# A change to a kernel

A Trainium2 kernel in Tile. Each change is traced through the code before it is run; then its result is given, and at the end why.

## The inputs

From the reference program:

~~~python
D_MODEL = 1024
BATCH = 1
SEQ = 512
DEPTH = 2
HEAD_DIM = 64
FOX_HEADS = 8
NSA_HEADS = 8
NSA_KV_HEADS = 2
NSA_GROUP = NSA_HEADS // NSA_KV_HEADS
CMP_BLOCK = 32
CMP_STRIDE = 16
CMP_HIDDEN = 4 * HEAD_DIM
SEL_BLOCK = 64
SEL_TOPK = 16
WINDOW = 512
Q_BLOCK = 128
ROPE_THETA = 500000.0
ROPE_DIM = HEAD_DIM // 4
D_FF = 4 * D_MODEL
RMS_EPS = 1e-6
FORGET_BIAS_INIT = 3.0
FORCE_SCORE = 1e6
NEG_BIG = -1e30
FOX_W = FOX_HEADS * HEAD_DIM
NSA_W = NSA_HEADS * HEAD_DIM
KV_W = NSA_KV_HEADS * HEAD_DIM
SPLITS = (FOX_W, FOX_W, FOX_W, FOX_HEADS, NSA_W, 6 * KV_W, 3 * NSA_HEADS, D_MODEL, D_MODEL)
D_IN = sum(SPLITS)
kernel_name = 'hybrid_fox_nsa_block'
_drawn_inputs = setup_inputs
def setup_inputs(seed: int = 0) -> dict:
    key = jax.random.key(seed)
    ks = jax.random.split(key, 17)
    f32 = jnp.float32
    nrm = lambda k, shape, fan_in: jax.random.normal(k, shape, f32) * fan_in ** -0.5
    return {
        'x': jax.random.normal(ks[0], (BATCH, SEQ, D_MODEL), f32),
        'norm_mix': 1.0 + 0.02 * jax.random.normal(ks[1], (DEPTH, D_MODEL), f32),
        'w_in': nrm(ks[2], (DEPTH, D_MODEL, D_IN), D_MODEL),
        'b_forget': FORGET_BIAS_INIT + 0.1 * jax.random.normal(ks[3], (DEPTH, FOX_HEADS), f32),
        'cmp_pos': 0.02 * jax.random.normal(ks[4], (DEPTH, 2, CMP_BLOCK, HEAD_DIM), f32),
        'cmp_w1': nrm(ks[5], (DEPTH, 2, CMP_BLOCK * HEAD_DIM, CMP_HIDDEN), CMP_BLOCK * HEAD_DIM),
        'cmp_b1': 0.02 * jax.random.normal(ks[6], (DEPTH, 2, CMP_HIDDEN), f32),
        'cmp_w2': nrm(ks[7], (DEPTH, 2, CMP_HIDDEN, HEAD_DIM), CMP_HIDDEN),
        'cmp_b2': 0.02 * jax.random.normal(ks[8], (DEPTH, 2, HEAD_DIM), f32),
        'w_o_fox': nrm(ks[9], (DEPTH, FOX_W, D_MODEL), FOX_W),
        'w_o_nsa': nrm(ks[10], (DEPTH, NSA_W, D_MODEL), NSA_W),
        'w_out': nrm(ks[11], (DEPTH, D_MODEL, D_MODEL), D_MODEL),
        'norm_mlp': 1.0 + 0.02 * jax.random.normal(ks[12], (DEPTH, D_MODEL), f32),
        'w_up': nrm(ks[13], (DEPTH, D_MODEL, D_FF), D_MODEL),
        'w_down': 0.5 * nrm(ks[14], (DEPTH, D_FF, D_MODEL), D_FF),
        'norm_final': 1.0 + 0.02 * jax.random.normal(ks[15], (D_MODEL,), f32),
    }
def setup_inputs(seed=0):
    import zlib
    import numpy as np
    out = dict(_drawn_inputs(seed))
    spreads = {}
    factors = {'norm_mix': 6.233,
     'b_forget': 3.511,
     'cmp_pos': 8.0,
     'cmp_b1': 8.0,
     'cmp_b2': 7.141,
     'norm_mlp': 3.565,
     'norm_final': 2.855}
    for name, (base, spread) in spreads.items():
        noise = np.random.default_rng([zlib.crc32(name.encode()), seed]).standard_normal(out[name].shape)
        drawn = base * np.exp(spread * noise) if base else spread * noise
        out[name] = __import__('jax').numpy.asarray(drawn.astype(out[name].dtype))
    for name, factor in factors.items():
        out[name] = (out[name] * factor).astype(out[name].dtype)
    return out
~~~

## The kernel

This version passes the check below. Parts that the changes do not touch are left out, as marked.

~~~python
from collections import deque
from contextlib import ExitStack
import numpy as np
import concourse.bacc as bacc
import concourse.bass as bass
import concourse.tile as tile
from concourse import mybir
from concourse.bass_utils import run_bass_kernel_spmd
F32 = mybir.dt.float32
F32R = mybir.dt.float32r
AF = mybir.ActivationFunctionType
OP = mybir.AluOpType
AX = mybir.AxisListType
L = 2
D = 1024
T = 512
KT = D // 128
NB = T // 128
# ... lines 19 to 44 left out
def constants():
# ... lines 46 to 55 left out
    t["cmask"] = np.where(ok, 0.0, NEG).astype(np.float32).reshape(128, 128)
    t["rowv"] = (q >= 31).astype(np.float32)
    cc, cs = rope_tables(np.arange(32) * 16 + 31)
    t["ccmp"] = np.concatenate([cc, cc], axis=1)
    t["scmp"] = np.concatenate([cs, cs], axis=1)
    return t
def col_blocks(w):
    k, m = w.shape
    return np.ascontiguousarray(w.reshape(k // 128, 128, m // 128, 128).transpose(2, 1, 0, 3))
def row_chunks(w):
    return np.ascontiguousarray(w.reshape(4, 2, 128, w.shape[1]).transpose(0, 2, 1, 3))
# ... lines 67 to 73 stand in the diff
        for p in range(4):
            order += [C_KA + 128 * p, C_QA + 128 * p]
        order += [C_KC, C_VC, C_KS, C_KW] + [C_QB + 128 * p for p in range(4)]
        order += [C_GA + 128 * m for m in range(8)] + [C_GB + 128 * m for m in range(8)]
        cols = np.concatenate([np.arange(c, c + 128) for c in order])
        wb.append(col_blocks(w[:, cols]))
        wva.append(row_chunks(w[:, C_VA:C_VA + 512]))
        g2 = np.concatenate([w[:, C_VS:C_VS + 128], w[:, C_VW:C_VW + 128],
                             w[:, C_F:C_F + 8], w[:, C_G:C_G + 24]], axis=1)
        wg2.append(row_chunks(g2))
        both = []
        for name in ("w_o_fox", "w_o_nsa"):
            b = col_blocks(a[name][l])
            both.append(b.reshape(4, 2, 128, 4 * 128).transpose(0, 2, 1, 3))
# ... lines 88 to 96 stand in the diff
        s["b2k"] = np.tile(a["cmp_b2"][l, 0], 2)[:, None]
        for n, i in (("pos_k", 0), ("pos_v", 1)):
            s[n] = a["cmp_pos"][l, i].reshape(16, 2, 64).transpose(1, 2, 0).reshape(128, 16)
        k2 = a["cmp_w2"][l, 0].reshape(2, 128, 64).transpose(1, 0, 2)
        s["w2k"] = np.concatenate([k2, k2], axis=2).reshape(128, 256)
        s["w2v"] = a["cmp_w2"][l, 1].reshape(2, 128, 64).transpose(1, 0, 2).reshape(128, 128)
        s["bf"] = np.broadcast_to(a["b_forget"][l], (128, 8))
        s["b2v"] = np.broadcast_to(a["cmp_b2"][l, 1], (128, 64))
# ... lines 105 to 112 stand in the diff
    d["gain"] = np.ascontiguousarray(np.stack(gains).reshape(5 * 8, 128).T, dtype=np.float32)
    cq, sq = rope_tables(np.arange(T))
    d["rope"] = np.ascontiguousarray(np.stack([cq, sq], axis=1))
    return d
def run(*gens):
    for g in gens:
        for _ in g:
            pass
class Body:
    def __init__(self, ctx, tc, nc, a):
        self.tc, self.nc, self.a = tc, nc, a
        P = lambda name, bufs, **kw: ctx.enter_context(tc.tile_pool(name=name, bufs=bufs, **kw))
        self.cp = P("cp", 1)
        self.sb = P("sb", 1)
# ... lines 127 to 139 stand in the diff
            self.nc.sync.dma_start(raw[:, :n], src)
            self.loaded.append((raw, src, n))
    def convert(self):
        nc = self.nc
        if not self.loaded:
            self.fetch()
        if not self.loaded:
            return
        raw, src, n = self.loaded.popleft()
        if self.spots:
            h, lo = self.spots.popleft()
        else:
            h = self.t("wh", [128, 1024], F32R)
            lo = self.t("wl", [128, 1024], F32R)
        nc.scalar.copy(h[:, :n], raw[:, :n])
        nc.vector.tensor_tensor(lo[:, :n], raw[:, :n], h[:, :n].bitcast(F32), op=OP.subtract)
        self.split.append((h, lo, src, n))
        self.fetch()
    def weights(self, src, n=1024):
        if not self.split:
            self.convert()
        h, lo, s, m = self.split.popleft()
        assert str(s) == str(src) and m == n, (s, src, n)
        return h, lo
    def ahead(self):
        if not self.split:
            self.convert()
    spots = ()
    raws = deque()
    def gemm(self, ps, w, k0, xs, ks=8, start=True, stop=True):
        h, lo = w
        mm = self.nc.tensor.matmul
        for i in range(ks):
            xh, xl = xs[i]
            c = slice((k0 + i) * 128, (k0 + i + 1) * 128)
            mm(ps, h[:, c], xh, start=start and i == 0, stop=False)
            mm(ps, h[:, c], xl, start=False, stop=False)
            mm(ps, lo[:, c], xh, start=False, stop=stop and i == ks - 1)
            if i == self.LEAD:
                self.ahead()
            if i % 2 == 1:
                yield
    LEAD = 1
    def block(self, src, xs, done, tag="mm"):
        w = self.weights(src)
        ps = self.p(tag)
        yield from self.gemm(ps, w, 0, xs)
        done(ps)
    def make_u(self, x, g, k):
        nc = self.nc
        h = self.t("uh", [128, T], F32R)
        lo = self.t("ul", [128, T], F32R)
        nc.scalar.activation(h, x, AF.Copy, scale=g[:, k:k + 1])
        nc.vector.scalar_tensor_tensor(lo, x, g[:, k:k + 1], h.bitcast(F32), op0=OP.mult, op1=OP.subtract)
        return h, lo
    def sumsq(self, x, acc, last=False):
# ... lines 196 to 208 left out
        (nc.vector if last else nc.gpsimd).tensor_tensor(o, s, acc[0], op=OP.add)
# ... lines 210 to 212 left out
    def rstd(self, acc, tags=("O", "O"), wait=iter(()), exp=True, copy=True):
        nc = self.nc
        n = acc[0].shape[-1] // 128
        ps = self.p(tags[0])
# ... lines 217 to 230 left out
        for _ in range(2):
            next(wait, None)
        ps = self.p(tags[1])[:, :128 * n]
# ... lines 234 to 238 left out
        R = self.t("r", [128, T], name="R")[:, :128 * n]
        nc.scalar.copy(R, ps)
        return R, rc
    def token_proj(self, srcs, n, banks, u):
        mm = self.nc.tensor.matmul
        for c in range(4):
            first = len(srcs[c]) == 2
            parts = []
            for j in range(2):
                if len(u) <= 2 * c + j:
                    self.first_u(u, 2 * c + j)
                if first:
                    h, lo = self.weights(srcs[c][j], n)
                    parts.append((h[:, :n], lo[:, :n]))
            if not first:
                h, lo = self.weights(srcs[c][0], 2 * n)
# ... lines 255 to 257 left out
            for j in range(2):
                uh, ul = u[2 * c + j]
                h, lo = parts[j]
                first, last = c == 0 and j == 0, c == 3 and j == 1
# ... lines 262 to 269 left out
    def roped(self, ps):
        nc = self.nc
        sh = self.t("tmp", [128, T])
# ... lines 273 to 276 left out
        nc.vector.tensor_tensor(o, o, sh, op=OP.add)
# ... lines 278 to 282 left out
    def hilo(self, x, scale):
        nc = self.nc
        hl = self.t("hl", [128, 2, T], F32R)
# ... lines 286 to 288 left out
    def k_pair(self, x, fox=None):
        hl = self.hilo(x, 1.0)
# ... lines 291 to 299 left out
    def q_pair(self, x, fox=False):
        hl = self.hilo(x, 0.125)
# ... lines 302 to 347 left out
    def transposes(self, u):
# ... lines 349 to 351 left out
        for g in range(3):
            ps = self.p("PT")
            if g < 2:
                todo = [(i, g) for i in range(g, NB)]
            else:
                todo = [(3, 3), (2, 2), (3, 2)]
# ... lines 358 to 361 left out
            lo = self.t("t2", [128, T], F32R, name="ptl")
# ... lines 363 to 366 left out
    def values(self, u):
# ... lines 368 to 373 left out
        last = u.get("last", True)
        todo = [(0, 0, 0, 512), (1, 1, 0, 384), (2, 2, 128, 256), (3, 2, 0, 128)]
# ... lines 376 to 389 left out
    def out_pair(self, o):
        nc = self.nc
        h = self.t("oh", [128, T], F32R)
        lo = self.t("ol", [128, T], F32R)
# ... lines 394 to 420 left out
    def compress(self, kc, vc, small, l):
        nc, a = self.nc, self.a
        A = []
        for x, pos in ((kc, "pos_k"), (vc, "pos_v")):
            t = [self.t("t2", [128, 8, 2, 32], name="ca") for _ in range(2)]
            v = x.rearrange("p (n j r) -> p r j n", j=8, r=2)
            for half in range(2):
# ... lines 428 to 430 left out
                for h in range(2):
                    for r in range(2):
                        copy = nc.scalar.copy if half else nc.vector.tensor_copy
# ... lines 434 to 438 left out
        def load(c):
            for i in range(2 if c < 8 else 0):
                raw = self.t(("oh", "ol")[i], [128, T], name="w1")
                nc.sync.dma_start(raw, a["w1"][l, i, c].rearrange("p j m -> p (j m)"))
                loaded.append(raw)
# ... lines 444 to 473 left out
        nc.scalar.activation(x3, x3, AF.Tanh, scale=float(np.sqrt(2.0 / np.pi)))
        G = self.t("tmp", [128, 4, 64], name="G")
        nc.vector.scalar_tensor_tensor(G, x3, 1.0, g, op0=OP.add, op1=OP.mult)
        G = G.rearrange("p (c i) n -> p c i n", c=2)
# ... lines 478 to 483 left out
        ps = self.p("S")
# ... lines 485 to 494 left out
        sh = self.t("tmp", [128, 64])
# ... lines 496 to 511 left out
    def cmp_probs(self, hk, q2):
# ... lines 513 to 522 left out
        for b in range(NB):
            sl = slice(b * 128, (b + 1) * 128)
# ... lines 525 to 546 left out
        for b in range(NB):
            sl = slice(b * 128, (b + 1) * 128)
# ... lines 549 to 560 left out
    def setup(self):
# ... lines 562 to 569 left out
        self.kcz = self.cp.tile([128, 2, 2, 224], F32R, name="kcz")
        nc.gpsimd.memset(self.kcz.bitcast(F32), 0.0)
        self.vz = self.cp.tile([128, 2, 2, 128], F32R, name="vz")
        nc.gpsimd.memset(self.vz.bitcast(F32), 0.0)
    def forget(self, z):
        nc = self.nc
        f = [self.t("s32", [128, 32], name="f") for _ in range(5)]
        e, s, s2, p, m = f
        nc.vector.scalar_tensor_tensor(e, z, -1.0, z, op0=OP.mult, op1=OP.min)
        nc.scalar.activation(e, e, AF.Exp)
        nc.vector.tensor_scalar(s, e, 2.0, None, op0=OP.add)
        nc.vector.reciprocal(s, s)
        nc.vector.tensor_mul(s, s, e)
        nc.vector.tensor_mul(s2, s, s)
        nc.vector.tensor_scalar(p, s2, 1.0 / 15, None, op0=OP.mult)
        for c in (13, 11, 9, 7, 5, 3):
            nc.vector.scalar_tensor_tensor(p, p, 1.0 / c, s2, op0=OP.add, op1=OP.mult)
        nc.vector.scalar_tensor_tensor(p, p, 1.0, s, op0=OP.add, op1=OP.mult)
        nc.vector.tensor_scalar(m, z, 0.0, None, op0=OP.min)
        nc.vector.scalar_tensor_tensor(p, p, 2.0, m, op0=OP.mult, op1=OP.subtract)
        ps = self.p("S")
        for b in range(NB):
            lg = p[:, b * 8:(b + 1) * 8]
            s = slice(b * 128, (b + 1) * 128)
# ... lines 594 to 596 left out
        nc.scalar.copy(self.CC[0:8], ps[:8])
        nc.vector.tensor_sub(self.CC[32:40], ps[:8], self.CC[0:8].bitcast(F32))
    BUFS.update(th=1, s32=5, gates=1, z=1)
    def bank(self):
        return self.p(self.turn_tag())
    def turn_tag(self):
        self.turn += 1
        return ("mm", "S", "PT", "O")[self.turn % 4]
    turn = -1
    def order(self, l):
        a = self.a
        flat = lambda ap: ap.rearrange("p k c -> p (k c)")
        wb = [flat(a["wb"][l, i]) for i in range(32)]
        for c in range(4):
            s = a["wva"][l, c]
            if l == 0 and c == 0:
                yield from ((s[:, j], 512) for j in range(2))
            else:
                yield flat(s), 1024
        yield from ((flat(a["wg2"][l, c]), 576) for c in range(4))
        for i in (0, 1, 2, 3, 8, 9, 4, 5, 6, 7, 10, 12, 13, 11):
            yield wb[i], 1024
        wo = [[flat(a["wo"][l, f, m]) for m in range(4)] for f in range(2)]
        for m in range(8):
            yield wb[16 + m], 1024
            if m % 2 == 1:
                yield wo[0][m // 2], 1024
            if m in (1, 3):
                yield wb[14 + m // 2], 1024
        yield from ((wb[24 + m], 1024) for m in range(8))
# ... lines 627 to 634 stand in the diff
        va = [self.p(t) for t in ("S", "S", "PT", "PT")]
        src = [[a["wva"][l, c].rearrange("p j m -> p (j m)")] for c in range(4)]
        if l == 0:
            src[0] = [a["wva"][l, 0][:, j] for j in range(2)]
        g = self.token_proj(src, 512, va, u)
        for _ in range(6 if l else 8):
            next(g)
        self.R, self.rc = R, rc = self.rstd(self.acc, ("O", "O"), wait=g)
        run(g)
        small = self.small
        g2 = [self.p(t) for t in ("mm", "mm", "O", "O")]
        g = self.token_proj([[a["wg2"][l, c].rearrange("p j m -> p (j m)")] for c in range(4)], 288, g2, u)
        VF = []
        for b in range(NB):
            v = self.t("va", [128, 8, 128], F32R, name="vf")
            pv = va[b].rearrange("p (h d) -> p h d", h=8)
            nc.scalar.activation(v[:, :, :64], pv, AF.Copy, scale=rc[:, b:b + 1])
            nc.vector.scalar_tensor_tensor(v[:, :, 64:], pv, rc[:, b:b + 1], v[:, :, :64].bitcast(F32),
                                           op0=OP.mult, op1=OP.subtract)
            VF.append(v)
        run(g)
# ... lines 656 to 658 left out
        rch = self.t("s4", [128, NB], name="rch")
        nc.vector.tensor_scalar(rch, rc, 0.5, None, op0=OP.mult)
        for b in range(NB):
            pv = g2[b][:, :256].rearrange("p (h d) -> p h d", h=4)
            r = rc[:, b:b + 1]
            nc.vector.scalar_tensor_tensor(z[:, b], g2[b][:, 256:264], r, small[:, OFF["bf"]:OFF["bf"] + 8],
                                           op0=OP.mult, op1=OP.add)
            nc.scalar.activation(th[:, b], g2[b][:, 264:288], AF.Tanh, scale=rch[:, b:b + 1])
            nc.scalar.activation(VN[:, b, :, :64], pv, AF.Copy, scale=r)
            nc.vector.scalar_tensor_tensor(VN[:, b, :, 64:], pv, r, VN[:, b, :, :64].bitcast(F32),
                                           op0=OP.mult, op1=OP.subtract)
        self.gates = gt = self.t("gates", [128, NB, 3, 8])
        nc.vector.tensor_scalar(gt, th.rearrange("p b (h c) -> p b c h", c=3), 0.5, 0.5, op0=OP.mult, op1=OP.add)
        for b in range(NB):
            nc.vector.tensor_scalar(gt[:, b, 0], gt[:, b, 0], self.const("rowv")[:, b:b + 1], None, op0=OP.mult)
        self.CRS = self.t("crs", [128, 2, T])
        nc.sync.dma_start(self.CRS, a["rope"])
        for i in range(2):
            nc.gpsimd.tensor_tensor(self.CRS[:, i], self.CRS[:, i], R, op=OP.mult)
        self.forget(z.rearrange("p b h -> p (b h)"))
        st = {}
        def proj(i, key, fn, tag="mm"):
            def done(ps):
                st[key] = fn(ps)
            return self.block(wb[i], u, done, tag)
        def fox_unit(h):
            p, e = divmod(h, 2)
            un = dict(q=lambda: st["qa", p][0][:, e], qx=lambda: st["qa", p][1][e], k=lambda: st["ka", p][:, e], O=[None],
                      ready=lambda: ("qa", p) in st and ("ka", p) in st,
                      v=lambda b: VF[b][:, h])
            def after():
                if e == 0:
                    st["oa", p] = self.t("tmp2", [128, T], name="o")
                self.out_half(un["O"][0], st["oa", p], e)
# ... lines 693 to 735 left out
        def half(kind, m, w):
            xs = ya if kind == 0 else yb
# ... lines 738 to 740 left out
        def gate_tanh(ps, tag="tmp"):
# ... lines 742 to 745 left out
        def gated(m0):
            for m in (m0, m0 + 1):
                yield from proj(16 + m, ("ga", m), gate_tanh)
            w = self.weights(a["wo"][l, 0, m0 // 2].rearrange("p i c -> p (i c)"))
            for m in (m0, m0 + 1):
                yield from half(0, m, w)
                nc.vector.scalar_tensor_tensor(MA[m // 2][:, m % 2], st["ga", m], 1.0, st["y"],
                                               op0=OP.add, op1=OP.mult)
        def fill2():
            yield from beside(cmp_gen(0), gated(0))
            yield from qproj(2)
            yield from gated(2)
            yield from qproj(3)
            yield from beside(cmp_gen(1), gated(4))
            yield from gated(6)
            for m in range(8):
                yield from proj(24 + m, ("gb", m), lambda ps: gate_tanh(ps, ("oh", "ol")[m % 2]))
# ... lines 763 to 767 left out
        yb = [st["ob", p] for p in range(4)]
        mixed = []
        def mix():
            y = MA[len(mixed) // 2][:, len(mixed) % 2]
            h = self.t("oh", [128, T], F32R)
            lo = self.t("ol", [128, T], F32R)
            nc.scalar.activation(h, y, AF.Copy, scale=0.5)
            nc.vector.scalar_tensor_tensor(lo, y, 0.5, h.bitcast(F32), op0=OP.mult, op1=OP.subtract)
            mixed.append((h, lo))
        for m in range(8):
            if m % 2 == 0:
                w = self.weights(a["wo"][l, 1, m // 2].rearrange("p i c -> p (i c)"))
            run(half(1, m, w))
            t, y = st["gb", m], MA[m // 2][:, m % 2]
            nc.vector.scalar_tensor_tensor(t, t, 1.0, st["y"], op0=OP.add, op1=OP.mult)
# ... lines 783 to 787 left out
        x = [self.t("t2", [128, T], name="x") for _ in range(KT)]
# ... lines 789 to 791 left out
        gm = self.gain[:, 16 * l + 8:16 * l + 16]
        u = []
        for m in range(8):
            ps = self.bank()
            w = self.weights(a["wout"][l, m].rearrange("p k c -> p (k c)"))
            run(self.gemm(ps, w, 0, mixed))
            nc.vector.tensor_add(x[m], x[m], ps)
            u.append(self.make_u(x[m], gm, m))
            acc = self.sumsq(x[m], acc, m == 7)
        return self.mlp(l, x, u, acc, gm)
# ... lines 802 to 881 stand in the diff
        nc, a = self.nc, self.a
        n = T // 2
        spots = []
        for _ in range(2):
            t = self.t("kd", [128, 2, 1024], F32R, name="wkd")
            spots.append((t[:, 0], t[:, 1]))
        for tag in ("va", "va", "q2"):
            spots.append(tuple(self.t(tag, [128, 1024], F32R, name="w" + tag) for _ in range(2)))
        t = self.t("vn", [128, 2, 1024], F32R, name="wvn")
        spots.append((t[:, 0], t[:, 1]))
        spots = deque(spots)
        self.spots = spots
        ws = []
        xs = [[(h[:, s], lo[:, s]) for h, lo in acts] for s in (slice(0, n), slice(n, T))]
        def weigh():
            ws.append(self.weights(wdn[len(ws)].rearrange("p k c -> p (k c)")))
        def products(f, m):
            if f == 0 and m:
                weigh()
            ps = self.bank()[:, :n]
            if f == 0 and m == 0:
                weigh()
                yield from self.gemm(ps, ws[0], 0, xs[f][:7], ks=7, stop=False)
                p1 = self.bank()[:, :n]
                weigh()
                yield from self.gemm(p1, ws[1], 0, xs[f][:7], ks=7, stop=False)
                yield from self.gemm(ps, ws[0], 7, xs[f][7:], ks=1, start=False)
                add(f, 0, ps)
                yield from self.gemm(p1, ws[1], 7, xs[f][7:], ks=1, start=False)
                add(f, 1, p1)
            else:
                yield from self.gemm(ps, ws[m], 0, xs[f])
                add(f, m, ps)
        def add(f, m, ps):
# ... lines 916 to 918 left out
            nc.scalar.activation(xm, xm, AF.Copy, scale=self.gain[:, 32 + m:33 + m])
        def out(f, wait):
            R, _ = self.rstd(acc[f], (self.turn_tag(), self.turn_tag()), wait=wait, exp=False, copy=f == 0)
            for k, w in ((0, 1), (1, 1), (2, 2), (4, 2), (6, 2)):
                y = self.t("t2", [128, 2, n], name="y")[:, :w]
                for j in range(w):
                    eng = nc.gpsimd if f == 0 and k + j in (0, 3, 5, 7) else nc.vector
                    eng.tensor_tensor(y[:, j], x[k + j][:, f * n:(f + 1) * n], R, op=OP.mult)
                nc.sync.dma_start(a["yT"][f, :, k:k + w], y)
        acc = [[], []]
        run(chain(*[products(0, m) for m in (0, 2, 3, 4, 5, 6, 7)]))
        rest = chain(*[products(1, m) for m in range(8)])
        for _ in range(6):
            next(rest)
        out(0, rest)
        run(rest)
        out(1, iter(()))
    FOX_FILL = 1.8
    NSA_FILL = 0.95
    BUFS.update(tmp2=1)
    WARM = 10
    def load_small(self, l):
        if l < L:
            self.small = self.t("small", [128, N_SMALL])
            self.nc.sync.dma_start(self.small, self.a["small"][l])
    def first_u(self, u, k):
        x = self.t("t2", [128, T], name="x")
        self.nc.sync.dma_start(x, self.a["xT"][k])
        u.append(self.make_u(x, self.gain[:, :8], k))
        self.acc = self.sumsq(x, self.acc, k == KT - 1)
    def go(self):
# ... lines 950 to 954 left out
        ones = self.t("tmp", [128, 128], name="ones")
        nc.vector.memset(ones, 1.0)
        ps = self.p("PT")
        for _ in range(self.WARM):
            nc.tensor.matmul(ps[:, :128], ones, ones, start=True, stop=True)
        warm = self.t("s4", [128, 1], name="warm")
        nc.scalar.activation(warm, ones[:, :1], AF.Exp)
        self.xs = [self.dp.tile([128, T], F32, name=f"xs{k}") for k in range(KT)]
        self.x_src = [a["xT"][k] for k in range(KT)]
        self.acc, u = [], []
        self.plan = deque(x for l in range(L) for x in self.order(l))
        self.loaded, self.split = deque(), deque()
        self.raws = deque(("e", "e"))
# ... lines 968 to 977 stand in the diff
        t34h = b.t("vn", [128, 2, 4, 256], F32R, name="t34")
        one = lambda tag: b.t(tag, [128, 4, 256], F32R, name="b_" + tag)
# ... lines 980 to 987 stand in the diff
            for i in (p, p + 4):
                t = b.t("t2", [128, T], name="bs")
                V.scalar_tensor_tensor(t, self.x[i], self.gm[:, i:i + 1], R, op0=OP.mult, op1=OP.mult)
                q.append(t)
                yield
            (b11, b12), (b21, b22) = ((t[:, :256], t[:, 256:]) for t in q)
            t12, t34 = (b.t("t2", [128, 2, 256], name="ts") for _ in range(2))
            V.tensor_tensor(t12[:, 0], b12, b11, op=OP.subtract)
            V.tensor_tensor(t12[:, 1], b22, t12[:, 0], op=OP.subtract)
            yield
            V.tensor_tensor(t34[:, 0], b12, b22, op=OP.subtract)
            V.tensor_tensor(t34[:, 1], b21, t12[:, 1], op=OP.subtract)
            yield
            A = nc.scalar
            A.copy(t12h[:, :, p], t12)
            A.copy(t34h[:, :, p], t34)
            A.copy(h11[:, p], b11)
            A.copy(h21[:, p], b21)
            A.activation(h22[:, p], b22, AF.Copy, scale=-1.0)
            f = lambda ap: ap.bitcast(F32)
            V.tensor_tensor(t12l[:, :, p], t12, f(t12h[:, :, p]), op=OP.subtract)
            yield
            V.tensor_tensor(t3l[:, p], t34[:, 0], f(t34h[:, 0, p]), op=OP.subtract)
            V.tensor_tensor(t4l[:, p], t34[:, 1], f(t34h[:, 1, p]), op=OP.subtract)
            yield
            V.tensor_tensor(l11[:, p], b11, f(h11[:, p]), op=OP.subtract)
            V.tensor_tensor(l21[:, p], b21, f(h21[:, p]), op=OP.subtract)
# ... lines 1015 to 1120 stand in the diff
def beside(a, b):
    for _ in b:
        next(a, None)
        yield
    yield from a
def alternate(a, b):
    live = [a, b]
    while live:
        for g in list(live):
            try:
                next(g)
            except StopIteration:
                live.remove(g)
# ... lines 1134 to 1140 stand in the diff
    with tile.TileContext(nc) as tc, ExitStack() as ctx:
        Body(ctx, tc, nc, a).go()
    return nc
def kernel(**inputs):
    arrays = layout({k: np.asarray(v) for k, v in inputs.items()})
    nc = build(arrays)
    r = run_bass_kernel_spmd(nc, [arrays], core_ids=[0])
    y = np.asarray(r.results[0]["yT"])
    return np.ascontiguousarray(y.transpose(0, 3, 2, 1)).reshape(1, T, D)
~~~

## The check

Each version is built for the chip and then run in the instruction-level simulator with its race detector on. The run must end, and the outputs must be finite and agree with the reference within bounds. A version can fail by a data race, a semaphore race, a deadlock, NaN or inf, wrong values, a read of memory that it has not written, or a refusal by the build. The simulator fills memory that was never written with NaN and refuses most reads of bytes that still belong to an earlier tile. Tile gives a tile its slot at its first write; tiles of one tag take their slots in the order in which the code first writes them, while other ready work may be reordered; a deadlock over slots is found when the kernel is built.

## Change 1, to the kernel above

~~~diff
--- before.py
+++ after.py
@@ -67,7 +67,7 @@
 def layout(a):
     d = {}
     d["xT"] = np.ascontiguousarray(a["x"].reshape(T, D).T.reshape(KT, 128, T))
-    wb, wva, wg2, wo, wout, wup, wdn, wd2, w1, small = ([] for _ in range(10))
+    wb, wva, wg2, wo, wout, wup, wdn, wds, w1, small = ([] for _ in range(10))
     for l in range(L):
         w = a["w_in"][l]
         order = []
@@ -88,9 +88,16 @@
         wo.append(np.stack(both))
         wout.append(col_blocks(a["w_out"][l]))
         wup.append(col_blocks(a["w_up"][l]))
-        wdn.append(col_blocks(a["w_down"][l][3072:]))
-        b = a["w_down"][l][:3072].reshape(6, 4, 128, 4, 2, 128)
-        wd2.append(b.transpose(0, 3, 2, 4, 1, 5).reshape(6, 4, 128, 1024))
+        wd = a["w_down"][l]
+        wdn.append(col_blocks(wd[:1024]))
+        kp = lambda r, p: (wd[r:r + 256 * p].reshape(p, 2, 128, 8, 128).transpose(3, 2, 1, 0, 4)
+                           .reshape(8, 128, 256 * p))
+        wds.append([kp(1024 * c, 4) for c in (1, 2)])
+        if l + 1 < L:
+            wd3 = kp(3072, 3)
+            wdt = (wd[3840:].reshape(2, 128, 2, 4, 128).transpose(2, 1, 3, 0, 4).reshape(2, 128, 1024))
+        else:
+            wde = col_blocks(wd[3072:])
         w1.append(a["cmp_w1"][l].reshape(2, 8, 2, 128, 256).transpose(0, 1, 3, 2, 4))
         s = {}
         s["b1"] = a["cmp_b1"][l].reshape(2, 2, 128).transpose(2, 1, 0).reshape(128, 4)
@@ -105,8 +112,9 @@
         small.append(np.concatenate([s[n] for n in COLS], axis=1))
     st = lambda v: np.ascontiguousarray(np.stack(v), dtype=np.float32)
     d["wb"], d["wva"], d["wg2"], d["wo"] = st(wb), st(wva), st(wg2), st(wo)
-    d["wout"], d["wup"], d["wdn"], d["wd2"], d["w1"], d["small"] = (
-        st(v) for v in (wout, wup, wdn, wd2, w1, small))
+    d["wout"], d["wup"], d["wdn"], d["wds"], d["w1"], d["small"] = (
+        st(v) for v in (wout, wup, wdn, wds, w1, small))
+    d["wd3"], d["wdt"], d["wde"] = st(wd3), st(wdt), st(wde)
     c = constants()
     d["const"] = np.ascontiguousarray(np.concatenate([c[n] for n in CONST], axis=1), dtype=np.float32)
     gains = [a["norm_mix"][0], a["norm_mlp"][0], a["norm_mix"][1], a["norm_mlp"][1], a["norm_final"]]
@@ -127,13 +135,13 @@
         self.ps = P("ps", 2, space=bass.MemoryType.PSUM)
         self.dp = P("dp", 1, space=bass.MemoryType.DRAM)
     BUFS = dict(raw=2, wh=2, wl=2, uh=8, ul=8, oh=8, ol=8, va=4, kd=2, q2=3, vn=1, e=2, t2=12, tmp=3,
-                hl=1, r=1, crs=1, small=1, cc=1, s4=6, big=1, kcz=1, g4=2)
+                hl=1, r=1, crs=2, small=1, cc=1, s4=6, big=1, kcz=1, g4=2)
     def t(self, tag, shape, dt=F32, name=None):
         return self.sb.tile(shape, dt, name=name or tag, tag=tag, bufs=self.BUFS[tag])
     def p(self, tag):
         return self.ps.tile([128, 512], F32, name="ps_" + tag, tag=tag, bufs=2)
     def fetch(self):
-        if self.plan:
+        if self.plan and self.plan[0] is not None:
             src, n, *tag = self.plan.popleft()
             tag = tag[0] if tag else self.raws.popleft() if self.raws else "raw"
             raw = self.t(tag, [128, 1024], name="raw")
@@ -627,8 +635,12 @@
         yield from ((wo[1][m], 1024) for m in range(4))
         yield from ((flat(a["wout"][l, m]), 1024) for m in range(8))
         yield from ((flat(a["wup"][l, j]), 1024) for j in range(self.PLAIN))
-        yield from ((a["wd2"][l, c, m], 1024, *(("crs",) if 4 * c + m > 5 else ())) for c in range(6) for m in range(4))
-        yield from ((flat(a["wdn"][l, m]), 1024, *(("crs",) if m == 0 else ())) for m in range(8))
+        yield from ((flat(a["wdn"][l, m]), 1024) for m in range(8))
+        yield None
+        if l + 1 < L:
+            yield from ((a["wdt"][m], 1024, "e") for m in range(2))
+        else:
+            yield from ((flat(a["wde"][m]), 1024, *(("e",) if m < 2 else ())) for m in range(8))
     def layer(self, l, u):
         nc, a = self.nc, self.a
         wb = a["wb"][l].rearrange("m p k c -> m p (k c)")
@@ -802,80 +814,125 @@
     PLAIN = 8
     def mlp(self, l, x, u, acc, gm):
         nc, a = self.nc, self.a
+        S = Pairs(self, l, x, gm)
+        c4 = lambda: self.t("crs", [128, 2, T], name="c")
+        def plain(c, out):
+            for i in range(2):
+                h = self.t("oh", [128, T], F32R)
+                lo = self.t("ol", [128, T], F32R)
+                nc.scalar.copy(h, c[:, i])
+                nc.vector.tensor_tensor(lo, c[:, i], h.bitcast(F32), op=OP.subtract)
+                out.append((h, lo))
+                yield
         R = None
         pend = []
         acts = []
-        def act(ps):
-            t = self.t("tmp", [128, T])
-            nc.vector.scalar_tensor_tensor(t, ps, 0.0, R, op0=OP.max, op1=OP.mult)
-            h = self.t("oh", [128, T], F32R)
-            lo = self.t("ol", [128, T], F32R)
-            nc.scalar.activation(t, t, AF.Square)
-            nc.scalar.copy(h, t)
-            nc.vector.tensor_tensor(lo, t, h.bitcast(F32), op=OP.subtract)
-            acts.append((h, lo))
-        def down(c, m, w):
-            ps = self.bank()
-            yield from self.gemm(ps, w, 4 * (m % 2), acts[4 * c:4 * c + 4], ks=4)
-            nc.vector.tensor_add(x[m], x[m], ps)
-        def downs():
-            for c in range(6):
-                for m in range(8):
-                    if m % 2 == 0:
-                        w = self.weights(a["wd2"][l, c, m // 2])
-                    yield lambda: run(down(c, m, w))
-        S = Strassen(self, l, x, gm)
-        D = downs()
-        raws = [None] * 16
-        g0 = self.PLAIN // 2
-        S.load(g0)
+        def act(ps, half):
+            c = half[0][:, half[1]]
+            nc.vector.scalar_tensor_tensor(c, ps, 0.0, R, op0=OP.max, op1=OP.mult)
+            nc.scalar.activation(c, c, AF.Square)
+            if half[1]:
+                run(plain(half[0], acts))
+        halves = []
+        S.load(0)
         for j in range(self.PLAIN):
             ps = self.bank()
             w = self.weights(a["wup"][l, j].rearrange("p k c -> p (k c)"))
             run(self.gemm(ps, w, 0, u))
-            if R is None and j == 0:
-                pend.append(ps)
+            if j % 2 == 0:
+                c = c4()
+            pend.append((ps, (c, j % 2)))
+            if j == 0:
                 continue
             if R is None:
                 R, _ = self.rstd(acc, (self.turn_tag(), self.turn_tag()))
                 prep = S.prepare(R)
-                for p in pend:
-                    act(p)
-            act(ps)
-            for _ in range(3):
-                next(prep, None)
-        conv = S.convert(g0)
-        for i in range(12):
-            next(D)()
-            if i < 7:
-                next(prep, None)
-                next(prep, None)
-            elif i == 7:
-                run(prep)
-            else:
-                next(conv, None)
-                next(conv, None)
-            if i == 10:
-                S.load(g0 + 1)
+            for p in pend:
+                act(*p)
+            pend = []
+            next(prep, None)
+            next(prep, None)
+        def downs():
+            for m in range(8):
+                ps = self.bank()
+                w = self.weights(a["wdn"][l, m].rearrange("p k c -> p (k c)"))
+                yield from self.gemm(ps, w, 0, acts)
+                nc.vector.tensor_add(x[m], x[m], ps)
+                yield
+        D = downs()
+        chunks = [S.chunk(c, 4) for c in (1, 2)]
+        if l + 1 < L:
+            chunks.append(S.chunk(3, 3))
+        conv = S.convert(0)
+        for i in range(25):
+            next(D)
+            if i % 5 == 0:
+                for _ in range(3):
+                    next(prep, None)
+            if i % 5 == 4:
+                if i == 14:
+                    S.load(1)
+                for _ in range(3):
+                    next(prep, None)
+                if i > 9:
+                    next(conv, None)
+                    next(conv, None)
+                    next(conv, None)
+        run(prep)
         run(conv)
-        for g, n in zip(range(g0, 16), (2, 2, 3, 3, 4, 4, 4, 4, 4, 4, 2, 0)):
-            S.load(g + 2)
-            S.unit(g, D, n, acts)
+        todo = deque()
+        up = lambda g: S.up(g, c4)
+        last = []
+        def ups(gs):
+            for g in gs:
+                yield g
+        c = up(4)
+        run(D)
+        todo.append(S.combos(c, chunks[0], 0))
+        for p, g in enumerate((5, 6, 7)):
+            c = up(g)
+            todo.append(S.combos(c, chunks[0], p + 1))
+            S.todo = todo
+        c = up(8)
+        S.down(chunks[0])
+        todo.append(S.combos(c, chunks[1], 0))
+        for p, g in enumerate((9, 10, 11)):
+            c = up(g)
+            todo.append(S.combos(c, chunks[1], p + 1))
+        c = up(12)
+        S.down(chunks[1])
+        self.plan.popleft()
+        self.fetch()
+        if l + 1 < L:
+            todo.append(S.combos(c, chunks[2], 0))
+            for p, g in enumerate((13, 14)):
+                c = up(g)
+                todo.append(S.combos(c, chunks[2], p + 1))
+            c = up(15)
+            todo.append(plain(c, last))
+            self.ahead()
+            S.down(chunks[2])
+        else:
+            todo.append(plain(c, last))
+            for g in (13, 14, 15):
+                c = up(g)
+                todo.append(plain(c, last))
+        S.flush()
         u_next = []
-        acts = acts[24:]
         if l + 1 < L:
             acc = []
             self.load_small(l + 1)
             for m in range(8):
                 ps = self.bank()
-                w = self.weights(a["wdn"][l, m].rearrange("p k c -> p (k c)"))
-                run(self.gemm(ps, w, 0, acts))
+                if m % 4 == 0:
+                    w = self.weights(a["wdt"][m // 4])
+                run(self.gemm(ps, w, 2 * (m % 4), last, ks=2))
                 nc.vector.tensor_add(x[m], x[m], ps)
                 acc = self.sumsq(x[m], acc, m == 7)
                 u_next.append(self.make_u(x[m], self.gain[:, 16 * l + 16:16 * l + 24], m))
                 nc.scalar.dma_start(self.xs[m], x[m])
         else:
-            self.last(x, acts, a["wdn"][l])
+            self.last(x, last, a["wde"])
         self.acc = acc
         return u_next
     def last(self, x, acts, wdn):
@@ -968,10 +1025,26 @@
         for l in range(L):
             u = self.layer(l, u)
             self.x_src = self.xs
-class Strassen:
+class Pairs:
     def __init__(self, body, l, x, gm):
         self.b, self.nc, self.l, self.x, self.gm = body, body.nc, l, x, gm
-        self.raw, self.ops = {}, {}
+        self.raw, self.ops, self.src = {}, {}, []
+        self.done = 0
+        self.todo = deque()
+        wup, wds = body.a["wup"][l], body.a["wds"][l]
+        flat = lambda m: wup[m].rearrange("p k c -> p (k c)")
+        up = lambda g: self.src.append((flat(2 * g + 1), flat(2 * g), 4))
+        up(4)
+        for c, gs in ((0, (5, 6, 7, 8)), (1, (9, 10, 11, 12))):
+            for g in gs:
+                up(g)
+            for i in range(4):
+                self.src.append((wds[c, 2 * i + 1], wds[c, 2 * i], 4))
+        for g in (13, 14, 15):
+            up(g)
+        if l + 1 < L:
+            for i in range(4):
+                self.src.append((body.a["wd3"][2 * i + 1], body.a["wd3"][2 * i], 3))
     def prepare(self, R):
         b, nc = self.b, self.nc
         t12h, t12l = (b.t("kd", [128, 2, 4, 256], F32R, name="t12") for _ in range(2))
@@ -980,8 +1053,9 @@
         t3l, t4l, h11, l11 = (one("va") for _ in range(4))
         h21, l21, h22 = (one("q2") for _ in range(3))
         l22 = one("hl")
-        self.xs = [(h11, l11), (t12h[:, 0], t12l[:, 0]), (t12h[:, 1], t12l[:, 1]), (t34h[:, 1], t4l),
-                   (t34h[:, 0], t3l), (h21, l21), (h22, l22)]
+        xs = [(h11, l11), (t12h[:, 0], t12l[:, 0]), (t12h[:, 1], t12l[:, 1]), (t34h[:, 1], t4l),
+              (t34h[:, 0], t3l), (h21, l21), (h22, l22)]
+        self.xs = [[(h[:, p], lo[:, p]) for p in range(4)] for h, lo in xs]
         V = nc.vector
         for p in range(4):
             q = []
@@ -1015,106 +1089,156 @@
             yield
             V.scalar_tensor_tensor(l22[:, p], b22, -1.0, f(h22[:, p]), op0=OP.mult, op1=OP.subtract)
             yield
-    def load(self, g):
-        if g < 16:
+    def chunk(self, c, n):
+        return [[None] * n for _ in range(7)]
+    def combos(self, c, xs, p):
+        b, nc = self.b, self.nc
+        V, A = nc.vector, nc.scalar
+        f = lambda ap: ap.bitcast(F32)
+        pair = lambda tag, dt=F32R: b.t(tag, [128, 2, 256], dt, name="k_" + tag)
+        t13, t24 = (pair("tmp", F32) for _ in range(2))
+        b11, b12, b21, b22 = (c[:, i, s] for i in range(2) for s in (slice(0, 256), slice(256, T)))
+        V.tensor_tensor(t13[:, 0], b12, b11, op=OP.subtract)
+        V.tensor_tensor(t13[:, 1], b12, b22, op=OP.subtract)
+        V.tensor_tensor(t24[:, 0], b22, t13[:, 0], op=OP.subtract)
+        V.tensor_tensor(t24[:, 1], b21, t24[:, 0], op=OP.subtract)
+        h13, h24 = pair("oh"), pair("oh")
+        A.copy(h13, t13)
+        A.copy(h24, t24)
+        yield
+        l13, l24 = pair("ol"), pair("ol")
+        V.tensor_tensor(l13, t13, f(h13), op=OP.subtract)
+        V.tensor_tensor(l24, t24, f(h24), op=OP.subtract)
+        yield
+        q = b.t(("wh", "wl")[p % 2], [128, 4, 256], F32R, name="k_q")
+        z = pair("t2")
+        A.copy(q[:, :2], c[:, :, :256])
+        A.activation(z[:, 0], b22, AF.Copy, scale=-1.0)
+        yield
+        V.tensor_tensor(q[:, 2:], c[:, :, :256], f(q[:, :2]), op=OP.subtract)
+        V.scalar_tensor_tensor(z[:, 1], b22, -1.0, f(z[:, 0]), op0=OP.mult, op1=OP.subtract)
+        for i, hl in enumerate(((q[:, 0], q[:, 2]), (h13[:, 0], l13[:, 0]), (h24[:, 0], l24[:, 0]),
+                                (h24[:, 1], l24[:, 1]), (h13[:, 1], l13[:, 1]), (q[:, 1], q[:, 3]),
+                                (z[:, 0], z[:, 1]))):
+            xs[i][p] = hl
+        yield
+    def flush(self):
+        while self.todo:
+            run(self.todo.popleft())
+    def load(self, k):
+        if k < len(self.src):
             b = self.b
-            self.raw[g] = []
-            for m in (2 * g + 1, 2 * g):
-                t = b.t(("e", "raw")[g % 2], [128, 1024], name="raw")
-                self.nc.sync.dma_start(t, b.a["wup"][self.l, m].rearrange("p k c -> p (k c)"))
-                self.raw[g].append(t)
-    def convert(self, g):
-        if g == 16:
+            *rows, p = self.src[k]
+            self.raw[k] = []
+            for r in rows:
+                t = b.t(("e", "raw")[k % 2], [128, 1024], name="raw")[:, :256 * p]
+                self.nc.sync.dma_start(t, r)
+                self.raw[k].append(t)
+    ORDER = (3, 0, 1, 2, 5, 4, 6)
+    def convert(self, k):
+        if k >= len(self.src):
             return
         b, nc = self.b, self.nc
-        r1, r2 = self.raw.pop(g)
-        a11, a12, a21, a22 = r1[:, :512], r1[:, 512:], r2[:, :512], r2[:, 512:]
-        s1, s2, s3, s4 = (b.t("t2", [128, 512], name="s") for _ in range(4))
-        G = nc.gpsimd
-        G.tensor_tensor(s1, a21, a22, op=OP.add)
-        G.tensor_tensor(s3, a11, a21, op=OP.add)
-        ops = self.ops[g] = []
-        for i, src in enumerate((a11, s1, s2, a12, s3, a22, s4)):
+        r1, r2 = self.raw.pop(k)
+        n = 128 * self.src[k][2]
+        a11, a12, a21, a22 = r1[:, :n], r1[:, n:], r2[:, :n], r2[:, n:]
+        ops = self.ops[k] = {}
+        V, G = nc.vector, nc.gpsimd
+        for i in self.ORDER:
             if i == 2:
-                nc.vector.tensor_tensor(s2, s1, a11, op=OP.add)
-                nc.vector.tensor_tensor(s4, s2, a12, op=OP.add)
-            h = b.t("uh", [128, 512], F32R, name="sh")
-            lo = b.t("ul", [128, 512], F32R, name="sl")
+                V.tensor_tensor(a22, a22, a11, op=OP.add)
+            elif i == 6:
+                V.tensor_tensor(a22, a22, a12, op=OP.add)
+            src = {0: a11, 4: a21, 5: a12}.get(i, a22)
+            h = b.t("uh", [128, 512], F32R, name="sh")[:, :n]
+            lo = b.t("ul", [128, 512], F32R, name="sl")[:, :n]
             nc.scalar.copy(h, src)
-            nc.vector.tensor_tensor(lo, src, h.bitcast(F32), op=OP.subtract)
-            ops.append((h, lo))
-            yield
-    def product(self, ps, g, i, new):
-        h, lo = self.ops[g][(0, 1, 2, 5, 4, 3, 6)[i]]
-        xh, xl = self.xs[i]
+            V.tensor_tensor(lo, src, h.bitcast(F32), op=OP.subtract)
+            ops[i] = (h, lo)
+            if i == 3:
+                G.dma_start(a22, a21, accum_op=OP.add)
+                G.dma_start(a21, a11, accum_op=OP.add)
+            yield
+    def product(self, ps, k, i, xs, new):
+        h, lo = self.ops[k][i]
+        n = len(xs[i])
         def mm(w, x, **kw):
             self.nc.tensor.matmul(ps, w, x, skip_group_check=True, **kw)
-        for p in range(4):
+        for p in range(n):
             c = slice(p * 128, (p + 1) * 128)
-            mm(h[:, c], xh[:, p], start=new and p == 0, stop=False)
-            mm(h[:, c], xl[:, p], start=False, stop=False)
-            mm(lo[:, c], xh[:, p], start=False, stop=p == 3)
-    def unit(self, g, D, n, acts):
+            xh, xl = xs[i][p]
+            mm(h[:, c], xh, start=new and p == 0, stop=False)
+            mm(h[:, c], xl, start=False, stop=False)
+            mm(lo[:, c], xh, start=False, stop=p == n - 1)
+    def unit(self, xs, out):
         b, nc = self.b, self.nc
-        V, A, G = nc.vector, nc.scalar, nc.gpsimd
-        conv = self.convert(g + 1)
-        todo = iter(range(n))
-        def between():
-            if next(todo, None) is not None:
-                next(D)()
-        def product(i, onto=None):
-            ps = b.bank()[:, :256] if onto is None else onto
-            self.product(ps, g, i, onto is None)
-            return ps
+        A = nc.scalar
+        k = self.done
+        self.done += 1
+        self.load(k + 2)
+        conv = self.convert(k + 1)
         bank = lambda: b.bank()[:, :256]
-        p1 = product(0)
-        c1 = b.t("tmp", [128, T], name="c1")
-        c2 = b.t("tmp", [128, T], name="c2")
-        yz = b.t("tmp2", [128, 2, 256], name="y")
+        def product(ps, i, new=False):
+            self.product(ps, k, i, xs, new)
+        def side():
+            next(conv, None)
+            while self.todo and next(self.todo[0], StopIteration) is StopIteration:
+                self.todo.popleft()
+        yz = b.t("tmp2", [128, 2, 256], name="yz")
         y, z = yz[:, 0], yz[:, 1]
-        q = bank()
-        A.activation(q, p1, AF.Copy, scale=-1.0)
-        next(conv, None)
-        p5 = product(1)
-        next(conv, None)
-        between()
-        product(2, q)
+        a, q, n = bank(), bank(), bank()
+        product(a, 0, True)
+        A.activation(q, a, AF.Copy, scale=-1.0)
+        side()
+        product(n, 1, True)
+        A.copy(z, n)
+        side()
+        product(q, 2)
         A.activation(y, q, AF.Copy, scale=-1.0)
-        next(conv, None)
-        product(5, p1)
-        A.activation(c1[:, :256], p1, AF.Relu)
-        next(conv, None)
-        between()
-        product(4, q)
+        side()
+        product(a, 5)
+        out(0, a)
+        side()
+        product(q, 4)
         r = bank()
         A.copy(r, q)
-        A.copy(z, p5)
-        V.tensor_tensor(c2[:, 256:], z, q, op=OP.add)
-        next(conv, None)
-        between()
-        product(3, r)
-        A.activation(c2[:, :256], r, AF.Relu)
-        pair = [None, None]
-        self.act(c2, pair, 0)
-        next(conv, None)
-        product(6, p5)
-        V.tensor_tensor(c1[:, 256:], y, p5, op=OP.subtract)
-        self.act(c1, pair, 1)
-        acts += pair
-        next(conv, None)
-        between()
+        out(1, q, z)
+        side()
+        product(n, 6)
+        out(2, n, y)
+        side()
+        product(r, 3)
+        out(3, r)
+        side()
         for _ in conv:
             pass
-    def act(self, c, pair, i):
-        b, nc = self.b, self.nc
-        h = b.t("oh", [128, T], F32R)
-        lo = b.t("ol", [128, T], F32R)
-        d = c[:, 256:]
-        nc.scalar.activation(d, d, AF.Relu)
-        nc.scalar.activation(c, c, AF.Square)
-        nc.scalar.copy(h, c)
-        nc.gpsimd.tensor_tensor(lo, c, h.bitcast(F32), op=OP.subtract)
-        pair[i] = (h, lo)
+    def up(self, g, c4):
+        V, A = self.nc.vector, self.nc.scalar
+        c = c4()
+        def out(i, ps, s=None):
+            if i == 0:
+                A.activation(c[:, 1, :256], ps, AF.Relu)
+            elif i == 1:
+                V.tensor_tensor(c[:, 0, 256:], s, ps, op=OP.add)
+            elif i == 2:
+                V.tensor_tensor(c[:, 1, 256:], s, ps, op=OP.subtract)
+                A.activation(c[:, :, 256:], c[:, :, 256:], AF.Relu)
+            else:
+                A.activation(c[:, 0, :256], ps, AF.Relu)
+                A.activation(c, c, AF.Square)
+        self.unit(self.xs, out)
+        return c
+    def down(self, xs):
+        self.flush()
+        V = self.nc.vector
+        for m in range(4):
+            x2, x1 = self.x[2 * m], self.x[2 * m + 1]
+            def out(i, ps, s=None):
+                xa = (x1[:, :256], x2[:, 256:], x1[:, 256:], x2[:, :256])[i]
+                if s is not None:
+                    V.tensor_tensor(xa, xa, s, op=OP.add)
+                V.tensor_tensor(xa, xa, ps, op=OP.subtract if i == 2 else OP.add)
+            self.unit(xs, out)
 def chain(*gens):
     for g in gens:
         yield from g
@@ -1134,7 +1258,7 @@
             else:
                 yield
 def build(arrays):
-    nc = bacc.Bacc("TRN2", target_bir_lowering=False, num_devices=1)
+    nc = bacc.Bacc("TRN2", target_bir_lowering=False, num_devices=1, dynamic_dma_scratch_size=8192)
     a = {k: nc.dram_tensor(k, v.shape, mybir.dt.from_np(v.dtype), kind="ExternalInput").ap()
          for k, v in arrays.items()}
     a["yT"] = nc.dram_tensor("yT", (2, 128, KT, T // 2), F32, kind="ExternalOutput").ap()
~~~

### Trace

**Step 1. Hunks in order.**
- `layout`: `wd2` goes. `wdn` takes rows 0–1023, `wds` holds chunks 1 and 2, `wd3` three pairs, `wdt` the last 256 rows, `wde` rows 3072 on.
- `BUFS`: `crs` goes from 1 to 2 slots, 4 KiB more per partition. `fetch` stops at a `None` in the plan.
- `order`: `wdn` (tag `raw`), `None`, then `wdt` or `wde` with tag `"e"`.
- `mlp`: plain activations, `downs`, and the sequence of `up`, `combos`, `down`, `plain`. Tags `crs`, `oh`, `ol`, `wh`, `wl`, `e`, `raw`.
- `Pairs`: a list `src`, `load`, `convert` with accumulating DMAs, `product`, `unit`, `up`, `down`.
- `build`: DMA scratch is 8192.

**Step 2. Layout.** `kp(r, p)` reshapes 256p rows to (p, 2, 128, 8, 128) and transposes to (8, 128, 2, p, 128). Even hidden blocks form the first half of a row and odd blocks the second. `combos` takes `c[:, 0]` (block 2g) as b11, b12 and `c[:, 1]` as b21, b22, so the halves match. Chunk 1 is blocks 8–15, which are g = 4..7. Chunk 3 is rows 3072–3839, g = 12..14. `wdt` is g = 15, read with `k0 = 2 * (m % 4)`, `ks=2`. The shapes agree.

**Step 3. `convert` in place.** The order is 3, 0, 1, 2, 5, 4, 6. Operand 3 is a22. Then a22 += a21 and a21 += a11 by GpSimd DMA. Operand 1 reads a21+a22, operand 2 adds a11, operand 4 reads a21+a11, operand 6 adds a12. The old index map (0, 1, 2, 5, 4, 3, 6) gives the same seven operands. The Trainium skill's DMA page puts accumulate on the GpSimd path only, which is the path used; it also says an accumulate needs a semaphore wait against other accesses of the same bytes. Both DMAs name tiles, so Tile draws those edges. The values are right.

**Step 4. `unit` algebra.** a = P0, q = −a + P2, y = −q, a += P5, q += P4, r = q + P3, n = P1 + P6, z = P1. The outputs are a, z+q, y−n, r, as before. `down` adds y and subtracts n for `i == 2`. q and r are seeded by ScalarE and then accumulated without a start. The skill's PSUM page says this needs the written bits set already. After `rstd`, eleven full-width `start` gemms pass over the four tags before unit 0; that makes set bits likely, though slot choice is not printed. The old code seeded q and r in the same way.

**Step 5. Does `S.load(1)` starve `wdn`?** Each m of `downs` takes five `next` calls, so i = 14 ends m = 2. The printed fetch logic keeps one loaded tile, so w4 is loaded by then. The `raw` writes are w4, L1a, L1b, w5. w5 waits for L1a, which is read in `convert(1)` inside `up(4)`. Unit 0 needs neither w5 nor its gemm, since `run(D)` comes after `up(4)`. The waiting work can be passed over, so there is no cycle here.

**Step 6. Slots of `uh`, `crs`, `oh`.** Seven operands live in eight `uh` slots. Each new one takes the slot of a product already issued. The third `crs` tile, first written in `up(6)`, waits for the fourth step of `combos` 0, which depends only on earlier work. Four combos take eight `oh` tiles; three combos and one `plain` also take eight. These close.

**Step 7. Numbering the units in layer 0.** From `Pairs.__init__`: k = 0 is g 4; 1–4 are g 5–8; 5–8 are chunk 0; 9–12 are g 9–12; 13–16 are chunk 1; 17–19 are g 13–15; 20–23 are `wd3`. `load(k + 2)` runs at the head of unit k, and `("e", "raw")[k % 2]` gives even k the tag `e`, two tiles per load.

**Step 8. Who takes `e` after chunk 1?** Unit 16 calls `load(18)`, which takes both `e` slots. Then `self.plan.popleft()` drops the `None` and `self.fetch()` loads `wdt[0]` with tag `"e"`. Unit 17 converts 18, which frees both slots: `wdt[0]` takes one. Unit 18, `up(14)`, calls `load(20)`, two more `e` tiles. The first takes the other slot; the second needs `wdt[0]`'s raw tile to be released. That release needs its conversion.

**Step 9. When can `wdt[0]` be converted?** `self.ahead()` after `up(15)` calls `convert`. In layer 0 `self.spots` is `()`, so `h = self.t("wh", ...)`. `wh` has two slots. Who holds them? `combos` takes `("wh", "wl")[p % 2]` for `k_q`: p = 0 takes `wh`, p = 1 `wl`, p = 2 `wh`. By the printed order, combos 0 runs in `up(13)`, combos 1 in `up(14)`, combos 2 in `up(15)`: four yields fit in seven `side()` calls. So p = 0 and p = 2 are written to `wh` before the `wh` tile of `ahead()`, and the order of first writes within a tag is kept.

**Step 10. When are those two freed?** `q[:, 0]`, `q[:, 2]` form `xs[0][p]` and `q[:, 1]`, `q[:, 3]` form `xs[5][p]`. Every unit of `S.down(chunks[2])`, k = 20..23, reads them through `product`. They are free only after unit 23. Unit 20 needs `ops[20]`, made by `convert(20)`, which reads both tiles of `load(20)`.

**Step 11. The ring.** `load(20)`'s second tile waits for `wdt[0]`'s raw tile. That tile waits for the copy into `h`. `h` waits for a `wh` slot. The slot waits for units 20–23. Unit 20 waits for `load(20)`. Can reordering break it? Each link is a slot or a data dependence, and `e` must give `wdt[0]` its slot before `load(20)`, since it is written earlier. No ready work outside the ring frees `e` or `wh`: `load(18)` is already gone, and the chunk-1 `k_q` tiles were freed after unit 16. The ring is closed.

**Step 12. Is it the same in layer 1?** There `wde[0]` and `wde[1]` take `e`, but `src` has 20 entries, so `load(20)` does nothing. `last` sets `spots` as well. Only layer 0 is hit.

**Step 13. Space and the rest.** `crs` grows 4 KiB while the scratch request is cut to 8192 against the 16 KiB that the skill's SBUF page gives; the total cannot be formed from the printed lines. The operands are legal: GpSimd touches SBUF only, and PSUM writes are fp32.

**Step 14. Weighing.** The arithmetic and the layout hold. The ring over `e` and `wh` in layer 0 is met on every schedule and comes up while the build assigns slots, before any value is computed. The forecast is a deadlock found by the build. The remaining doubt lies in left-out lines that might change a slot count.

Verdict before the run: it deadlocks (chance of passing: 5 in 100).

### Result

The version deadlocked.

~~~text
DeadlockException: Deadlock detected!
Tile raw_7683 (needed by I-7684, InstDMACopy from kernel.py::1135) is waiting for a slot of tag 'e' of pool 'sb' (bufs=2); all of that tag's slots are held by raw_7522, raw_7681.
Tile wh_7992 (needed by I-7994, InstTensorCopy from kernel.py::162) is waiting for a slot of tag 'wh' (without tag= or offset=, a tile's tag is its name) of pool 'sb' (bufs=2); all of that tag's slots are held by k_q_7600, k_q_7912.
Tile raw_8120 (needed by I-8121, InstDMACopy from kernel.py::1135) is waiting for a slot of tag 'raw' (without tag= or offset=, a tile's tag is its name) of pool 'sb' (bufs=2); all of that tag's slots are held by raw_7837, raw_7839.
Tile qx_9006 (needed by I-9007, InstMemset from kernel.py::320) is waiting for a slot of tag 'oh' of pool 'sb' (bufs=8); all of that tag's slots are held by k_oh_7558, k_oh_7559, k_oh_7714, k_oh_7715, k_oh_7870, k_oh_7871, oh_7998, oh_8002.
Tile qx_9010 (needed by I-9011, InstMemset from kernel.py::320) is waiting for a slot of tag 'ol' of pool 'sb' (bufs=8); all of that tag's slots are held by k_ol_7579, k_ol_7580, k_ol_7735, k_ol_7736, k_ol_7891, k_ol_7892, ol_7999, ol_8003.
If the tiles on a line above must be live at the same time, raise bufs= for their tag or give some of them another tag.
  line 1270, in kernel: nc = build(arrays)
  line 1265, in build: with tile.TileContext(nc) as tc, ExitStack() as ctx:
~~~

## Trying a fix

Step 11 found this ring. `raw_7683` is the second tile of `load(20)`, barred from `e` by `raw_7522` (`wdt[0]`) and `raw_7681`; `wh_7992` waits for `k_q_7600` and `k_q_7912`. A repair must defer every layer 0 prefetch past the last `load`, since `raw_8120` shows later ones sticking too.

~~~diff
--- before.py
+++ after.py
@@ -902,6 +902,4 @@
         c = up(12)
         S.down(chunks[1])
-        self.plan.popleft()
-        self.fetch()
         if l + 1 < L:
             todo.append(S.combos(c, chunks[2], 0))
@@ -911,7 +909,11 @@
             c = up(15)
             todo.append(plain(c, last))
+            S.down(chunks[2])
+            self.plan.popleft()
+            self.fetch()
             self.ahead()
-            S.down(chunks[2])
         else:
+            self.plan.popleft()
+            self.fetch()
             todo.append(plain(c, last))
             for g in (13, 14, 15):
~~~

In layer 0 both `wdt` tiles now take `e` after `load(22)`, and the next plan tile takes `raw` after `load(23)`. Their `wh` and `wl` tiles wait only for units 20 to 23, which no longer wait for them. Layer 1 keeps its order, and no space is added. The risk lies in what the deadlock hid: the accumulating DMAs under the race detector, the seeded PSUM sums, accuracy, and slot counts in left-out lines. Chance of passing: 77 in 100.

The patched version passed the check.

The pass confirms that the deferred fetch ends the deadlock; the patched version was not run on a chip. The patch cures the fault and gives up only the early place of the prefetch. Two readings in the cause are false. "must defer" is too strong: for the two `wdt` tiles, past `load(22)`, the last on `e`, is enough. "`raw_8120` shows" no stuck prefetch: line 1135 is the one in `load`, so it is a later `load` tile.

## Why change 1 failed

The deciding rule is stated with the check: tiles of one tag are first written in code order, so a later pair of `load` cannot pass a prefetched tile on its tag. The prefetch was released only through a conversion whose output slots the later products had to free.

Before the change, the tiles of the plan in `mlp` took `raw` or `crs`, which left `e` to `S.load`. No operand of `product` was kept in `wh` or `wl` either, so a conversion never waited for a `product` call to free a slot there.

On a chip. The build stops while the instructions are being ordered, so no program exists and nothing reaches a chip.

The trace in hindsight. The forecast was right and reached the real ring; steps 8 to 11 decide it. One slip: step 1 has "`wdt` or `wde` with tag `"e"`", but only two of the eight `wde` loads carry it (`if m < 2`); step 12 is consistent with that. The unit numbers, eleven gemms, 20 and 24 entries of `src` and eight `oh` tiles recount correctly. Step 4 called the written bits only likely, and step 13 left the space total open. The patched version changes neither and passes, so for the check the seeded sums come out right and the tiles fit. The doubt about slot counts is settled too: `e` 2, `wh` 2, `oh` 8.

To carry over. When a prefetch is moved ahead of later loads that share its tag, follow its tile to the conversion that releases it, and check that the conversion's own output slots are not held until those later loads have been consumed.
